# A change to a kernel

A Trainium2 kernel in raw Bass. Each change is traced through the code before it is run; then its result is given, and at the end why.

## The inputs

From the reference program:

~~~python
D_MODEL = 1024
BATCH = 1
SEQ = 512
DEPTH = 2
GRID_W = 64
NA_HEADS = 8
NA_HEAD_DIM = 64
NA_WIN_ROWS = 8
NA_WIN_COLS = 16
MLA_HEADS = 8
MLA_Q_RANK = 256
MLA_KV_RANK = 128
MLA_NOPE_DIM = 64
MLA_ROPE_DIM = 32
MLA_V_DIM = 64
ROPE_THETA = 10000.0
D_FF = 4 * D_MODEL
Q_BLOCK = 128
NORM_EPS = 1e-6
NA_WIDTH = NA_HEADS * NA_HEAD_DIM
MLA_WIDTH = MLA_HEADS * MLA_V_DIM
IN_SIZES = (NA_WIDTH, NA_WIDTH, NA_WIDTH, MLA_Q_RANK, MLA_KV_RANK, MLA_ROPE_DIM, 2 * D_MODEL)
IN_COLS = sum(IN_SIZES)
RPB_ROWS = 2 * NA_WIN_ROWS - 1
RPB_COLS = 2 * NA_WIN_COLS - 1
DEPTH_2 = 1
HEAD_DIM = 64
MIX_WIDTH = D_MODEL
GROUP_WIDTH = MIX_WIDTH // 4
CONV_WIDTH = 3
POOL_WINDOWS = (2, 4, 8, 16)
POOL_GROUP = GROUP_WIDTH // len(POOL_WINDOWS)
DSA_HEADS = GROUP_WIDTH // HEAD_DIM
IDX_HEADS = 8
IDX_DIM = 64
DSA_TOPK_MAX = 256
MOBA_HEADS = GROUP_WIDTH // HEAD_DIM
MOBA_BLOCK = 256
MOBA_TOPB_MAX = 3
REL_BUCKETS = 32
REL_MAX_DIST = 128
N_ATTN_HEADS = DSA_HEADS + MOBA_HEADS
def setup_inputs(seed=0):
    out = dict(first_inputs(seed))
    for name, value in second_inputs(seed + 1).items():
        if name != "x":
            out[name + "_2"] = value
    return out
def setup_inputs(seed=0):
    import zlib
    import numpy as np
    out = dict(_drawn_inputs(seed))
    spreads = {}
    factors = {'b_gate': 8.0,
     'rpb': 7.759,
     'g_q': 8.0,
     'g_kv': 3.471,
     'pool_scale_2': 3.005,
     'g_ple_2': 23.337}
    for name, (base, spread) in spreads.items():
        noise = np.random.default_rng([zlib.crc32(name.encode()), seed]).standard_normal(out[name].shape)
        drawn = base * np.exp(spread * noise) if base else spread * noise
        out[name] = __import__('jax').numpy.asarray(drawn.astype(out[name].dtype))
    for name, factor in factors.items():
        out[name] = (out[name] * factor).astype(out[name].dtype)
    return out
~~~

## The kernel

This version passes the check below. Parts that the changes do not touch are left out, as marked.

~~~python
from collections import Counter
from contextlib import ExitStack, contextmanager
import numpy as np
import concourse.bass as bass
from concourse import mybir
F32 = mybir.dt.float32
F32R = mybir.dt.float32r
I32 = mybir.dt.int32
ALU = mybir.AluOpType
ACT = mybir.ActivationFunctionType
AX = mybir.AxisListType
P = 128
D = 1024
S = 512
KT = D // P
TT = S // P
DEPTH = 2
CH = 2048
# ... lines 19 to 24 left out
C_Q, C_K, C_V, C_CQ, C_CKV, C_UQ, C_UKV = 0, 2, 4, 6, 7, 8, 9
C_GNA, C_BNA, C_GMLA, C_BMLA, C_OUT, C_FF = 10, 14, 16, 20, 22, 26
FFJ = 4
C_LAYER = C_FF + 8 * FFJ
# ... lines 29 to 36 stand in the diff
class View:
    def __init__(self, eng, made, per, entered):
        self.eng, self.made, self.per, self.entered = eng, made, per, entered
        self.n = Counter()
# ... lines 41 to 44 left out
    def value(self, name, n):
        prologue, layer, ff = self.per.get(name, (0, 0, 0))
        if self.l is not None:
            n = self.l * (layer + FFJ * ff) + (prologue + n)
        if self.j is not None:
            n = n + self.j * ff
        return n
    def next(self, name, k=1, unit=1):
        self.n[name] += k * unit
        return self.value(name, self.n[name])
    def count(self, name, k):
        return self.value(name, self.n[name] + k)
    def skip(self, name, k=1):
        self.n[name] += k
    def own(self, name):
        return self.value(name, self.p[name])
    def tick(self, name, unit=1):
        frame = 0 if self.l is None else 3 if self.last else 2 if self.j is not None else 1
        self.made[name][frame] += unit
        self.p[name] += unit
        return unit
    @contextmanager
    def layers(self):
        self.n, self.p = Counter(), Counter()
        with self.eng.Fori(0, DEPTH) as l:
            self.l = l
            yield
        self.n, self.p = Counter(), Counter()
        self.l = DEPTH
        self.last = True
    @contextmanager
    def ff(self):
        n0, p0 = Counter(self.n), Counter(self.p)
        self.eng.sem_inc(self.entered)
        with self.eng.Fori(0, FFJ) as j:
            self.j = j
            yield
        self.j = None
        self.n, self.p = n0, p0
        for name, (_, _, ff) in self.per.items():
# ... lines 85 to 95 stand in the diff
    with ExitStack() as ctx:
        def sem(name):
            return ctx.enter_context(nc.semaphore(name))
        x_in = sem("x_in")
        consts_in = sem("consts_in")
        pos_in = sem("pos_in")
        c_sig = sem("c_sig")
        ang_ready = sem("ang_ready")
        sin_done = sem("sin_done")
        vec_ready = sem("vec_ready")
        lin_full = sem("lin_full")
        lin_out = sem("lin_out")
        sq_ready = sem("sq_ready")
        sq_used = sem("sq_used")
# ... lines 110 to 140 left out
        prod_ready = sem("prod_ready")
        p_in = sem("p_in")
        dve_chain = sem("dve_chain")
# ... lines 144 to 156 stand in the diff
        w_hi = sem("w_hi")
        w_split = sem("w_split")
        mlp_entered = sem("mlp_entered")
# ... lines 160 to 167 left out
        raw = fixed("raw", [2, CH])
        whi = fixed("whi", [2, CH], F32R)
        wlo = fixed("wlo", [2, CH], F32R)
        ident = fixed("ident", [P])
        ones = fixed("ones", [P])
# ... lines 173 to 182 left out
        modf = mod[:].rearrange("p l m -> p (l m)")
# ... lines 184 to 186 left out
        cact = fixed("cact", [KT])
        modraw = fixed("modraw", [32])
# ... lines 189 to 194 left out
        arena0 = top[0]
        arena_end = nc.sbuf_usable_end
        def at(name, kb, shape, dt=F32):
# ... lines 198 to 204 stand in the diff
        posi = at("posi", 50, [S], I32)
        ang = at("ang", 52, [2, S])
        kk = at("kk", 56, [2, S])
# ... lines 208 to 213 left out
        Vo = at("Vo", 40, [3, S])
        relt = at("relt", 46, [NAH, 384])
        comb = at("comb", 58, [2, 3, 256])
# ... lines 217 to 223 stand in the diff
        craw = at("craw", 56, [3, S])
        cn_hi = at("cn_hi", 62, [3, S], F32R)
        cn_lo = at("cn_lo", 68, [3, S], F32R)
# ... lines 227 to 265 left out
        ps = ctx.enter_context(nc.psum_tensor("ps", [P, 8, 512], F32))
        B_S, B_T, B_O, B_N = 2, 4, 6, 7
# ... lines 268 to 271 left out
        na_units, mla_units, b2_units = [], [], []
# ... lines 273 to 299 left out
        def rpb_rows(l, h):
            o = a["rpb_rev"][bass.ds(l, 1), h]
            return bass.AP(tensor=o.tensor, offset=o.offset + 33, ap=[[1, 16], [48, 8], [1, 384]])
        def rel_wide(h):
            return bass.AP(tensor=relscr.tensor, offset=640 * h, ap=[[1, P], [1, S]])
        block = ctx.enter_context(nc.Block())
        @block.sync
        def _(sp):
            v = View(sp, made, per, mlp_entered)
            xv = a["x"].rearrange("o (r c) d -> (o c) r d", r=ROWS)
            for t in range(TT):
                sp.dma_start(xin[:, t, :], xv[16 * t:16 * t + 16]).then_inc(x_in, v.tick("x_in", 16))
            for dst, src in ((ident, "ident"), (ones, "ones"), (namask, "namask"), (vec1, "vec1"),
# ... lines 313 to 326 stand in the diff
                    sp.wait_ge(w_split, 2 * i + (k - 1))
                    sp.dma_start(raw[:, k, :], a["w_stream"][bass.ds(2 * i + k, 1)]
# ... lines 329 to 339 stand in the diff
            sc = nc.scalar
            def split_hi(c):
                k = c % 2
                if v.l is None:
                    n = 16 * (c // 2 + 1)
                else:
                    if v.last and c >= C2_END:
                        return
                    n = v.l * (8 * C_LAYER) + 16 * (c // 2 + 1)
                    if v.j is not None:
                        n = n + v.j * 64
                act.wait_ge(raw_landed[k], n)
                sc.activation(whi[:, k, :], raw[:, k, :], ACT.Copy).then_inc(w_hi, 1)
            def evac(i, dst, func=ACT.Copy, rows=slice(0, P), cols=S, **kw):
                act.wait_ge(lin_full, v.next("lin_full"))
                sc.activation(dst, ps[rows, i % 2, 0:cols], func, **kw).then_inc(lin_out, v.tick("lin_out"))
                act.wait_ge(lin_out, v.own("lin_out"))
                v.skip("lin_out")
            def square(t, src):
                if t >= 2:
                    act.wait_ge(sum_step, v.next("sum_step"))
                sc.activation(sq[:, t % 2, :], src, ACT.Square).then_inc(sq_ready, v.tick("sq_ready"))
                if t == KT - 1:
                    act.wait_ge(sum_step, v.next("sum_step", 2))
            def norm(n_tiles, dim, src=None, hi=None, shift=None):
                for t in range(n_tiles if src else 0):
                    if t >= 2:
                        act.wait_ge(sq_used, v.next("sq_used"))
                    sc.activation(sq[:, t % 2, :], src(t), ACT.Square).then_inc(sq_ready, v.tick("sq_ready"))
                act.wait_ge(sq_used, v.next("sq_used", min(2, n_tiles) if src else 1))
                sc.activation(std[:], ps[:, B_N, :], ACT.Sqrt, bias=eps[:, 0:1],
                              scale=1.0 / dim).then_inc(std_ready, v.tick("std_ready"))
                act.wait_ge(std_ready, v.own("std_ready"))
                for t in range(n_tiles if hi else 0):
                    act.wait_ge(scaled_ready, v.next("scaled_ready"))
                    if shift is None:
                        ins = sc.activation(hi(t), tmp[:, t % 2, :], ACT.Copy)
                    else:
# ... lines 378 to 384 stand in the diff
                    if i < len(units):
                        w = units[i]["n"]
                        biased = units[i]["bias"] is not None
                        act.wait_ge(max_ready, v.count("max_ready", i + 1))
                        src = sb[:, i % 2, 0:w] if biased else ps[:, B_S + i % 2, 0:w]
                        sc.activation(p[:, i % 4, 0:w], src, ACT.Exp, bias=nmax[:, i % 4, :],
                                      scale=-1.0 if biased else 1.0,
                                      accum_out=rsum[:, i % 4, :]).then_inc(exp_done, v.tick("exp_done"))
                    u = i - 3
                    if 0 <= u < len(units):
                        w = units[u]["n"]
                        act.wait_ge(pt_full, v.count("pt_full", u + 1))
                        if u >= 2:
                            act.wait_ge(pv_done, v.count("pv_done", u - 1))
                        sc.activation(pt[:, u % 2, 0:w], ps[:, B_T + u % 2, 0:w],
                                      ACT.Copy).then_inc(pt_copied, v.tick("pt_copied"))
                    u = i - 4
                    if units is b2_units and u >= 0 and u % 8 == 7:
                        act.wait_ge(pv_done, v.count("pv_done", u + 1))
                        sc.activation(act_hi[:, (6, 7, 4, 5)[u // 8], :], ps[:, B_O, :],
                                      ACT.Copy).then_inc(o_hi, v.tick("o_hi"))
# ... lines 406 to 415 stand in the diff
                v.skip("pv_done", len(units))
                act.wait_ge(o_copied, v.next("o_copied", len(units) // 8))
            act.wait_ge(consts_in, v.next("consts_in", 8, 16))
            sc.activation(csig[:], cT[:], ACT.Sigmoid).then_inc(c_sig, v.tick("c_sig"))
            act.wait_ge(c_sig, v.own("c_sig"))
            act.wait_ge(ang_ready, v.next("ang_ready"))
            sc.activation(sinT[:], ang[:, 0, :], ACT.Sin)
            sc.activation(cosT[:], ang[:, 1, :], ACT.Sin).then_inc(sin_done, v.tick("sin_done"))
            act.wait_ge(sin_done, v.own("sin_done"))
            for t in range(KT):
                evac(t, x[:, t, :])
# ... lines 427 to 429 left out
            with v.layers():
                act.wait_ge(vec_ready, v.next("vec_ready"))
# ... lines 432 to 464 left out
                for t in range(4):
                    act.wait_ge(lin_full, v.next("lin_full"))
# ... lines 467 to 474 left out
                for t in range(4):
                    evac(n, rraw[:, t, :], scale=96 ** -0.5)
                    n += 1
                split_hi(C_UQ + 2)
                for t in range(4):
                    act.wait_ge(lin_full, v.next("lin_full"))
                    b = ps[:, n % 2, :]
# ... lines 482 to 484 left out
                    v.skip("lin_out")
                    n += 1
                for t in range(TT):
                    evac(n, Vm[:, t, :])
# ... lines 489 to 495 stand in the diff
                        sc.activation(os_hi[:, t, :], (o_na, o_mla)[br][:, t, :], ACT.Copy).then_inc(osplit_hi, v.tick("osplit_hi"))
                        act.wait_ge(osplit_hi, v.own("osplit_hi"))
                    for c in range(4):
                        for i in range(2):
                            t = 2 * c + i
                            k = V_BG + 8 * br + t
                            evac(n, gsig[:, t, :], ACT.Sigmoid, bias=cur[:, k:k + 1])
# ... lines 503 to 525 left out
                act.wait_ge(vec2_ready, v.next("vec2_ready"))
# ... lines 527 to 559 left out
            act.wait_ge(lin_full, v.next("lin_full"))
            sc.activation(relrow[0:8, P - 1:P - 1 + S], ps[0:8, 0, :], ACT.Copy).then_inc(lin_out, v.tick("lin_out"))
# ... lines 562 to 619 left out
            for c in range(H2T):
                act.wait_ge(lin_full, v.next("lin_full"))
                sc.activation(std[:], ps[:, n % 2, :], ACT.Sigmoid)
                sc.activation(sq[:, 0, :], ps[:, n % 2, :], ACT.Copy).then_inc(lin_out, v.tick("lin_out"))
# ... lines 624 to 628 left out
                act.wait_ge(prod_ready, v.next("prod_ready"))
                sc.activation(h2_hi[:, c, :], tmp[:, c % 2, :], ACT.Copy).then_inc(hi_ready, v.tick("hi_ready"))
                act.wait_ge(hi_ready, v.own("hi_ready"))
            for t in range(KT):
                act.wait_ge(half_used, v.next("half_used"))
                split_hi(C2_DOWN + 2 * t + 2)
                act.wait_ge(lin_full, v.next("lin_full"))
                sc.activation(fraw[:, t, :], ps[:, n % 2, :], ACT.Copy).then_inc(lin_out, v.tick("lin_out"))
# ... lines 637 to 641 left out
            act.dma_start(pin[:], a["p_2"].rearrange("a o (t p) d -> p (a o t) d", p=P)).then_inc(p_in, v.tick("p_in", 16))
# ... lines 643 to 661 left out
            for t in range(TT):
# ... lines 663 to 665 left out
                act.dma_start(out.rearrange("o (t p) d -> t (o p) d", p=P)[t], outb[:, t, :]).then_inc(fin_out, v.tick("fin_out", 16))
            act.wait_ge(fin_out, v.next("fin_out", TT, 16))
        @block.vector
        def _(dve):
            v = View(dve, made, per, mlp_entered)
            ve = nc.vector
            def chain(ins):
                ins.then_inc(dve_chain, v.tick("dve_chain"))
                dve.wait_ge(dve_chain, v.own("dve_chain"))
            def low(dst, src, hi, done):
                ve.tensor_tensor(dst, src, hi.bitcast(F32), ALU.subtract).then_inc(sems[done], v.tick(done))
                dve.wait_ge(sems[done], v.own(done))
            def norm(n_tiles, src, scale, hi, lo, shift=None):
                dve.wait_ge(std_ready, v.next("std_ready"))
                chain(ve.reciprocal(rstd[:], std[:]))
                for t in range(n_tiles + 1):
                    if t < n_tiles:
                        ve.scalar_tensor_tensor(tmp[:, t % 2, :], src(t), scale(t), rstd[:],
                                                         ALU.mult, ALU.mult).then_inc(scaled_ready, v.tick("scaled_ready"))
# ... lines 685 to 695 left out
            def add_square(t):
                dve.wait_ge(sq_ready, v.next("sq_ready"))
# ... lines 698 to 701 left out
                ins.then_inc(sum_step, v.tick("sum_step"))
                dve.wait_ge(sum_step, v.own("sum_step"))
            def norm_add(src, w0):
                dve.wait_ge(std_ready, v.next("std_ready"))
                chain(ve.reciprocal(rstd[:], std[:]))
                for t in range(KT):
# ... lines 708 to 710 left out
                    ve.tensor_tensor(x[:, t, :], x[:, t, :], tmp[:, t % 2, :],
                                     ALU.add).then_inc(x_ready, v.tick("x_ready"))
# ... lines 713 to 736 left out
            def attend(units, p, sb, obuf):
                for i in range(len(units) + 4):
                    if i < len(units):
                        u = units[i]
                        n = u["n"]
                        if units is na_units and i % TT == 0:
                            bias_tables(u["head"])
                        dve.wait_ge(s_full, v.count("s_full", i + 1))
                        src = ps[:, B_S + i % 2, 0:n]
                        if u["sel"] is not None:
                            chain(ve.tensor_tensor(sb[:, i % 2, 0:n], src, u["sel"], ALU.add))
                            src = sb[:, i % 2, 0:n]
                        if u["bias"] is not None:
                            dve.sem_inc(bias_step, v.tick("bias_step"))
                            ins = ve.tensor_tensor_reduce(
                                out=sb[:, i % 2, 0:n], in0=src, in1=u["bias"], scale=-1.0,
                                scalar=-TAKEN, op0=ALU.add, op1=ALU.min, accum_out=nmax[:, i % 4, :])
                        else:
                            ins = ve.tensor_reduce(nmax[:, i % 4, :], src, AX.X, ALU.max, negate=True)
                        ins.then_inc(max_ready, v.tick("max_ready"))
                    w = i - 2
                    if 0 <= w < len(units):
                        n = units[w]["n"]
                        dve.wait_ge(exp_done, v.count("exp_done", w + 1))
                        chain(ve.reciprocal(rinv[:, w % 4, :], rsum[:, w % 4, :]))
                        ve.tensor_scalar(p[:, w % 4, 0:n], p[:, w % 4, 0:n], rinv[:, w % 4, :], None,
                                         ALU.mult).then_inc(p_ready, v.tick("p_ready"))
                    w = i - 4
                    if w >= 0 and w % 8 == 7:
                        dve.wait_ge(pv_done, v.count("pv_done", w + 1))
                        if units is b2_units:
                            dve.wait_ge(o_hi, v.next("o_hi"))
                            t = (6, 7, 4, 5)[w // 8]
                            low(act_lo[:, t, :], ps[:, B_O, :], act_hi[:, t, :], "o_copied")
                        else:
                            ve.tensor_copy(obuf[:, w // 8, :], ps[:, B_O, :]).then_inc(
                                o_copied, v.tick("o_copied"))
                    if units is b2_units and i < 16:
                        for m in range(3 * i, 3 * i + 3):
                            topk_round(m)
                dve.wait_ge(o_copied, v.own("o_copied"))
                v.skip("s_full", len(units))
                v.skip("exp_done", len(units))
# ... lines 780 to 786 stand in the diff
                                 posi[:].rearrange("p (r c) -> p c r", r=ROWS)))
            chain(ve.tensor_scalar(ang[:, 0, :], kk[:, 0, :], invf[:, 0:1], None, ALU.mult))
            big = 12582912.0
            chain(ve.tensor_scalar(kk[:, 0, :], ang[:, 0, :], 0.5 / np.pi, 0.0, ALU.mult, ALU.add))
            chain(ve.tensor_scalar(kk[:, 1, :], ang[:, 0, :], 0.5 / np.pi, 0.25, ALU.mult, ALU.add))
            chain(ve.tensor_scalar(kk[:], kk[:], big, None, ALU.add))
            chain(ve.tensor_scalar(kk[:], kk[:], big, None, ALU.subtract))
# ... lines 794 to 797 left out
            for c in (c1, c2, c3):
                chain(ve.scalar_tensor_tensor(ang[:], kk[:], -c, ang[:], ALU.mult, ALU.add))
            chain(ve.tensor_scalar(ang[:, 1, :], ang[:, 1, :], float(np.pi / 2), None, ALU.add))
            chain(ve.tensor_scalar(ang[:], ang[:], -3.1415925, 3.1415925, ALU.max, ALU.min))
            ve.tensor_scalar(ang[:, 0, :], ang[:, 0, :], invf[:, 1:2], None, ALU.mult).then_inc(ang_ready, v.tick("ang_ready"))
# ... lines 803 to 813 stand in the diff
                                     mod[:, bass.ds(v.l, 1), 0:16].rearrange("p o m -> p (o m)")))
                ins = ve.scalar_tensor_tensor(scl[:, 0, :], cur[:, M_SCA:M_SCA + 8], 1.0,
                                              cur[:, V_GMIX:V_GMIX + 8], ALU.add, ALU.mult)
                ins.then_inc(vec_ready, v.tick("vec_ready"))
                dve.wait_ge(vec_ready, v.own("vec_ready"))
                dve.wait_ge(vec_ready, v.next("vec_ready"))
# ... lines 820 to 823 left out
                v.skip("lin_out", 16)
                attend(na_units, p_sb, s_sb, o_na)
                v.skip("lin_out", 2)
# ... lines 827 to 856 left out
                ve.scalar_tensor_tensor(scl[:, 1, :], cur[:, M_SCM:M_SCM + 8], 1.0,
                                        cur[:, V_GMLP:V_GMLP + 8], ALU.add,
                                        ALU.mult).then_inc(vec2_ready, v.tick("vec2_ready"))
                dve.wait_ge(vec2_ready, v.own("vec2_ready"))
# ... lines 861 to 882 left out
                def residual():
                    for t in range(KT + 1):
                        if t < KT:
                            dve.wait_ge(lin_out, v.next("lin_out"))
                            ve.tensor_tensor(x[:, t, :], x[:, t, :], ybuf[:, t % 2, :],
                                             ALU.add).then_inc(x_ready, v.tick("x_ready"))
# ... lines 889 to 895 left out
                with v.ff():
                    for t in range(KT + 1):
                        if t < KT:
                            dve.wait_ge(lin_out, v.next("lin_out"))
                            ve.tensor_tensor(squ[:, t % 2, :], rel_u[:, t % 2, :],
                                                      rel_u[:, t % 2, :], ALU.mult).then_inc(square_ready, v.tick("square_ready"))
# ... lines 902 to 909 left out
            for t in range(KT):
                if t >= 2:
                    dve.wait_ge(permuted, v.next("permuted"))
                ve.scalar_tensor_tensor(tmp[:, t % 2, :], x[:, t, :],
                                                 vec2[:, W_GF + t:W_GF + t + 1], rstd[:],
                                                 ALU.mult, ALU.mult).then_inc(scaled_ready, v.tick("scaled_ready"))
# ... lines 916 to 925 left out
            for t in range(2):
# ... lines 927 to 933 left out
                ve.tensor_tensor(zc[:, t, :], ct[:, 1, :], zc[:, 4 + t, :], ALU.mult).then_inc(ya_ready, v.tick("ya_ready"))
# ... lines 935 to 979 left out
            for c in range(H2T):
                dve.wait_ge(lin_out, v.next("lin_out", 2))
                chain(ve.tensor_tensor(tmp[:, c % 2, :], sq[:, 0, :], std[:], ALU.mult))
                ve.tensor_tensor(tmp[:, c % 2, :], tmp[:, c % 2, :], sq[:, 1, :], ALU.mult).then_inc(prod_ready, v.tick("prod_ready"))
                dve.wait_ge(prod_ready, v.own("prod_ready"))
# ... lines 985 to 997 left out
            for t in range(KT):
                dve.wait_ge(lin_out, v.next("lin_out"))
                chain(ve.tensor_tensor(pg[:, t, :], pg[:, t, :], ybuf[:, t % 2, :], ALU.mult))
                ve.tensor_tensor(x[:, t, :], x[:, t, :], pg[:, t, :], ALU.add).then_inc(x_ready, v.tick("x_ready"))
                dve.wait_ge(x_ready, v.own("x_ready"))
        @block.tensor
        def _(pe):
            v = View(pe, made, per, mlp_entered)
            te = nc.tensor
            def bank(n):
                if v.n["lin_out"] >= 1:
                    pe.wait_ge(lin_out, v.count("lin_out", -1))
                v.skip("lin_out")
                return ps[:, n % 2, :]
            def chunk(c):
# ... lines 1013 to 1015 left out
                pe.wait_ge(w_split, n)
# ... lines 1017 to 1024 left out
            def linear(n, c, tiles, kts, cols, src, wait=None, each=None):
# ... lines 1026 to 1029 left out
                if wait is not None and tiles == 2:
                    b = [bank(n), bank(n + 1)]
                    for k in range(kts):
                        pe.wait_ge(sems[wait], v.next(wait))
                        for i in range(2):
                            ins = part(b[i], i, k)
                            if k == kts - 1:
                                ins.then_inc(lin_full, v.tick("lin_full"))
                    return n + tiles
                for i in range(tiles):
                    b = bank(n + i)
                    for k in range(kts):
                        if i == 0 and wait is not None:
                            pe.wait_ge(sems[wait], v.next(wait))
                        ins = part(b, i, k)
                    ins.then_inc(lin_full, v.tick("lin_full"))
                return n + tiles
            def by_token(n, c, kts, cols, src, width):
                wh, wl = chunk(c)
                for t in range(TT):
                    b = bank(n + t)
                    for k in range(kts):
                        o = k * cols + (cols - width)
# ... lines 1053 to 1056 left out
                    ins.then_inc(lin_full, v.tick("lin_full"))
                return n + TT
            def norm(n_tiles):
                for t in range(n_tiles):
                    pe.wait_ge(sq_ready, v.next("sq_ready"))
                    te.matmul(ps[:, B_N, :], ones[:], sq[:, t % 2, :], start=(t == 0),
                              stop=(t == n_tiles - 1)).then_inc(sq_used, v.tick("sq_used"))
            def norm_x(steps=KT):
                pe.wait_ge(sum_step, v.next("sum_step", steps))
# ... lines 1066 to 1072 stand in the diff
                        if i >= 2:
# ... lines 1074 to 1091 stand in the diff
                        if w >= 2:
                            pe.wait_ge(pt_copied, v.count("pt_copied", w - 1))
                        for b_ in range(units[w]["n"] // P):
                            ins = te.transpose(ps[:, B_T + w % 2, P * b_:P * b_ + P],
                                               p[:, w % 4, P * b_:P * b_ + P], ident[:])
                        ins.then_inc(pt_full, v.tick("pt_full"))
                    w = i - 4
                    if w >= 0:
                        u = units[w]
                        if w % 8 == 0 and w:
                            pe.wait_ge(o_copied, v.count("o_copied", w // 8))
                        pe.wait_ge(pt_copied, v.count("pt_copied", w + 1))
                        r = 64 * (u["head"] % 2)
                        o = ps[r:r + 64, B_O, P * u["t"]:P * u["t"] + P]
                        nb = u["n"] // P
                        for b_ in range(nb):
                            ins = te.matmul(o, u["v"][b_], pt[:, w % 2, P * b_:P * b_ + P],
                                            start=(b_ == 0), stop=(b_ == nb - 1))
                        ins.then_inc(pv_done, v.tick("pv_done"))
                for name in ("exp_done", "p_ready", "pt_copied"):
                    v.skip(name, len(units))
                pe.wait_ge(o_copied, v.next("o_copied", len(units) // 8))
            pe.wait_ge(consts_in, v.next("consts_in", 8, 16))
            pe.wait_ge(x_in, v.next("x_in", TT, 16))
            for t in range(KT):
                b = bank(t)
# ... lines 1118 to 1136 stand in the diff
                n = linear(0, C_Q, 2, KT, 256, h, wait="act_ready")
                for c in range(C_Q + 1, C_V):
                    n = linear(n, c, 2, KT, 256, h)
                for c in (C_V, C_V + 1):
# ... lines 1141 to 1147 stand in the diff
                norm(2)
                norm(1)
                cn = lambda k: (cn_hi[:, k, :], cn_lo[:, k, :])
                n = linear(n, C_UQ, 8, 2, 1024, cn, wait="act_ready")
                pe.wait_ge(act_ready, v.next("act_ready"))
                ckv = lambda k: (cn_hi[:, 2, :], cn_lo[:, 2, :])
                n = linear(n, C_UKV, 4, 1, 1024, ckv)
# ... lines 1155 to 1161 stand in the diff
                    for c in range(4):
                        n = linear(n, (C_GNA, C_GMLA)[br] + c, 2, KT, 256, h)
                    for c in range(2):
# ... lines 1165 to 1179 left out
            te.matmul(ps[0:8, 0, :], relT[0:32, :], onehot[0:32, 0:S], start=True, stop=True).then_inc(lin_full, v.tick("lin_full"))
# ... lines 1181 to 1193 left out
            ins.then_inc(lin_full, v.tick("lin_full"))
# ... lines 1195 to 1198 left out
            for t in range(2):
                b = bank(n)
                te.matmul(b, poolw[:, t, :], zc[:, 6 + t, :], start=True, stop=True).then_inc(lin_full, v.tick("lin_full"))
# ... lines 1202 to 1219 left out
            for t in range(KT):
                b = bank(n)
                for half in range(2):
# ... lines 1223 to 1229 left out
                    if half == 0:
                        ins.then_inc(half_used, v.tick("half_used"))
                ins.then_inc(lin_full, v.tick("lin_full"))
# ... lines 1233 to 1235 left out
            pe.wait_ge(p_in, v.next("p_in", 1, 16))
            for t in range(2):
# ... lines 1238 to 1240 left out
                ins.then_inc(lin_full, v.tick("lin_full"))
# ... lines 1242 to 1247 left out
            for t in range(TT):
                for k in range(2):
# ... lines 1250 to 1253 left out
                    ins.then_inc(lin_full, v.tick("lin_full"))
                    n += 1
    return made
def host_constants():
# ... lines 1258 to 1260 left out
    ones = np.ones((P, P), f32)
# ... lines 1262 to 1284 left out
def chunks(w, cols):
    k, n = w.shape
    c = w.reshape(k // P, P, n // cols, cols).transpose(2, 1, 0, 3).reshape(n // cols, P, -1)
    return np.pad(c, ((0, 0), (0, 0), (0, CH - c.shape[2])))
def columns(v):
    return v.reshape(-1, P).T
def kernel(**inputs):
# ... lines 1292 to 1294 left out
    stream, vec1 = [], []
    for l in range(DEPTH):
# ... lines 1297 to 1312 left out
        for j in range(FFJ):
            stream += [chunks(i["w_ff1"][l][:, D * j:D * j + D], 256),
                       chunks(i["w_ff2"][l][D * j:D * j + D], 256)]
        vec1.append(np.concatenate([columns(i[k][l]) for k in ("g_mix", "g_mlp", "b_gate", "g_q", "g_kv")], 1))
# ... lines 1317 to 1319 left out
    for k in (0, 1, 2, 3, 4, 5, 10, 11, 7):
        stream.append(chunks(part(k), 256))
    stream.append(chunks(np.concatenate([part(8), part(8), part(9), np.zeros((D, 120), w.dtype)], 1), 256))
    stream += [chunks(part(6), 256), chunks(part(12), 256), chunks(i["w_out_2"][0], 256)]
    gu = i["w_gate_up_2"][0].reshape(D, 2, H2T, P).transpose(0, 2, 1, 3).reshape(D, -1)
    stream.append(chunks(gu, 256))
    down = chunks_down(i["w_down_2"][0])
# ... lines 1327 to 1333 stand in the diff
    poolw = np.zeros((P, 2, P), np.float32)
    for k in range(4):
        r = slice(64 * (k % 2), 64 * (k % 2) + 64)
        poolw[r, k // 2, r] = i["pool_w_2"][0, k]
    vec2 = np.concatenate([columns(v) for v in (
# ... lines 1339 to 1346 stand in the diff
    arrays = {k: np.ascontiguousarray(v) for k, v in arrays.items()}
    counts = {}
    for final in (False, True):
        nc = bacc.Bacc("TRN2", target_bir_lowering=False, num_devices=1)
        aps = {k: nc.dram_tensor("in_" + k, v.shape, mybir.dt.from_np(v.dtype), kind="ExternalInput").ap()
               for k, v in arrays.items()}
        out = nc.dram_tensor("out", (1, S, D), F32, kind="ExternalOutput").ap()
        made = build(nc, counts, aps, out)
        counts = {k: (m[0], m[1], m[2]) for k, m in made.items()}
    r = run_bass_kernel_spmd(nc, [{"in_" + k: v for k, v in arrays.items()}], core_ids=[0])
    return r.results[0]["out"]
def chunks_down(w):
    c = w.reshape(2, 11, P, KT, P).transpose(3, 0, 2, 1, 4).reshape(2 * KT, P, 11 * P)
    return np.pad(c, ((0, 0), (0, 0), (0, CH - 11 * P)))
~~~

## The check

Each version is built for the chip and then run in the instruction-level simulator with its race detector on. The run must end, and the outputs must be finite and agree with the reference within bounds. A version can fail by a data race, a semaphore race, a deadlock, NaN or inf, wrong values, a read of memory that it has not written, or a refusal by the build. The simulator fills memory that was never written with NaN and refuses most reads of bytes that still belong to an earlier tile.

## Change 1, to the kernel above

~~~diff
--- before.py
+++ after.py
@@ -29,8 +29,8 @@
 C2_Z, C2_VI, C2_OUT, C2_GU, C2_DOWN, C2_PG, C2_PP, C2_END = 0, 10, 13, 17, 39, 55, 59, 60
 H2T = 22
 N_CHUNK = DEPTH * C_LAYER + C2_END
-ADA_PRO = 16
-ADA_LAY = 32
+ADA_PRO = 4
+ADA_LAY = 4
 V_GMIX, V_GMLP, V_BG, V_GQ, V_GKV, NV1 = 0, 8, 16, 32, 34, 35
 W_GF, W_PRE, W_PS, W_CW, W_MPOST, W_FPRE, W_FPOST, W_PLE, NV2 = 0, 8, 16, 18, 24, 32, 40, 48, 56
 M_SHA, M_SCA, M_GA, M_SHM, M_SCM, M_GM = (NV1 + 8 * i for i in range(6))
@@ -85,11 +85,11 @@
             self.n[name] += FFJ * ff
             self.p[name] += FFJ * ff
 SIGNALS = """
-x_in consts_in pos_in c_sig ang_ready sin_done vec_ready lin_full lin_out sq_ready sq_used
+ada2_seen x_in consts_in pos_in c_sig ang_ready sin_done vec_ready lin_full lin_out sq_ready sq_used
 std_ready scaled_ready hi_ready act_ready x_ready vodd_in bias_in s_full max_ready exp_done
 p_ready pt_full pt_copied pv_done o_copied permuted rope_done osplit_hi osplit_ready merged_ready
 square_ready small2_in rel_ready rel_out wide_in ix_full ix_relu ix_used ya_ready pool_d o_hi
-prod_ready p_in dve_chain fin_out sum_step ada2_used vec2_ready half_used bias_step
+prod_ready p_in dve_chain fin_out sum_step ada2_used acc_ready vec2_ready half_used bias_step
 """.split()
 def build(nc, per, a, out):
     made = {n: [0, 0, 0, 0] for n in SIGNALS}
@@ -144,13 +144,17 @@
         fin_out = sem("fin_out")
         sems = dict(osplit_ready=osplit_ready, act_ready=act_ready, o_copied=o_copied)
         raw_landed = [sem(f"raw_landed{k}") for k in range(2)]
-        ada_landed = [sem(f"ada_landed{k}") for k in range(4)]
+        ada_landed = [sem(f"ada_landed{k}") for k in range(KT)]
         ada2_landed = [sem(f"ada2_landed{k}") for k in range(2)]
         ada_used = sem("ada_used")
+        ada_sum = sem("ada_sum")
         ada_full = sem("ada_full")
         ada_taken = sem("ada_taken")
+        cact_ready = sem("cact_ready")
         sum_step = sem("sum_step")
+        ada2_seen = sem("ada2_seen")
         ada2_used = sem("ada2_used")
+        acc_ready = sem("acc_ready")
         vec2_ready = sem("vec2_ready")
         bias_step = sem("bias_step")
         half_used = sem("half_used")
@@ -198,7 +202,8 @@
             off = arena0 + int(kb * 1024)
             assert off + 4 * int(np.prod(shape)) <= arena_end, (name, kb, arena0, arena_end)
             return nc.alloc_sbuf_tensor_at(name, [P] + shape, dt, offset=off)
-        ada = at("ada", 0, [4, CH])
+        ada = at("ada", 0, [KT, D])
+        acc = at("acc", 62, [2, D])
         xin = at("xin", 32, [TT, D])
         cT = at("cT", 49, [KT])
         csig = at("csig", 49.5, [KT])
@@ -217,7 +222,9 @@
         p_sb = at("p_sb", 64, [4, S])
         pt_sb = at("pt_sb", 72, [2, S])
         s_sb = at("s_sb", 76, [2, S])
-        ada2 = at("ada2", 80, [2, KT * P])
+        ada2 = at("ada2", 80, [2, D])
+        acc_na = at("acc_na", 8, [D])
+        acc_mla = at("acc_mla", 56, [D])
         qT = at("qT", 16, [MLAH, S])
         kT = at("kT", 32, [MLAH, S])
         Vm = at("Vm", 48, [TT, S])
@@ -313,14 +320,14 @@
                              (vec2, "vec2"), (modf, "bada"), (cT, "cT"), (invf, "invf")):
                 sp.dma_start(dst if dst is modf else dst[:], a[src]).then_inc(consts_in, v.tick("consts_in", 16))
             sp.dma_start(posi[:], a["positions"].broadcast_to((P, S))).then_inc(pos_in, v.tick("pos_in", 16))
+            for k in range(KT):
+                sp.dma_start(ada[:, k, :], a["w_ada"][k]).then_inc(ada_landed[k], 16)
             for k in range(2):
                 sp.dma_start(raw[:, k, :], a["w_stream"][k]).then_inc(raw_landed[k], 16)
-            for k in range(4):
-                sp.dma_start(ada[:, k, :], a["w_ada"][k]).then_inc(ada_landed[k], 16)
-            with sp.Fori(1, ADA_PRO // 4) as i:
-                for k in range(4):
-                    sp.wait_ge(ada_used, 4 * i + (k - 3))
-                    sp.dma_start(ada[:, k, :], a["w_ada"][bass.ds(4 * i + k, 1)]
+            with sp.Fori(1, ADA_PRO) as i:
+                for k in range(KT):
+                    sp.wait_ge(ada_used, KT * i + (k + 1 - KT))
+                    sp.dma_start(ada[:, k, :], a["w_ada"][bass.ds(KT * i + k, 1)]
                                  .rearrange("o p f -> (o p) f")).then_inc(ada_landed[k], 16)
             with sp.Fori(1, N_CHUNK // 2) as i:
                 for k in range(2):
@@ -329,11 +336,47 @@
                                  .rearrange("o p f -> (o p) f")).then_inc(raw_landed[k], 16)
         @block.gpsimd
         def _(pool):
-            with pool.Fori(0, N_CHUNK // 2) as i:
-                for k in range(2):
-                    pool.wait_ge(w_hi, 2 * i + (k + 1))
-                    nc.gpsimd.tensor_tensor(wlo[:, k, :], raw[:, k, :], whi[:, k, :].bitcast(F32),
-                                            ALU.subtract).then_inc(w_split, 1)
+            v = View(pool, made, per, mlp_entered)
+            def split_lo(c, n):
+                pool.wait_ge(w_hi, n + 1)
+                nc.gpsimd.tensor_tensor(wlo[:, c % 2, :], raw[:, c % 2, :],
+                                        whi[:, c % 2, :].bitcast(F32),
+                                        ALU.subtract).then_inc(w_split, 1)
+            def split_pairs(pairs, first):
+                with pool.Fori(0, pairs) as i:
+                    for k in range(2):
+                        split_lo(k, 2 * i + (first + k))
+            def modulation(acc, first):
+                for h in range(KT * first, KT * (first + 2)):
+                    k = h % KT
+                    pool.wait_ge(ada2_landed[h % 2], v.l * (8 * KT * ADA_LAY) + 16 * (h // 2 + 1))
+                    pool.sem_inc(ada2_seen, v.tick("ada2_seen"))
+                    if k == 0:
+                        if h > KT * first:
+                            pool.wait_ge(lin_full, v.next("lin_full"))
+                            pool.sem_inc(ada2_seen, v.tick("ada2_seen"))
+                        ins = nc.gpsimd.tensor_scalar(acc[:], ada2[:, h % 2, :], cact[:, k:k + 1],
+                                                      None, ALU.mult)
+                    else:
+                        ins = nc.gpsimd.scalar_tensor_tensor(
+                            acc[:], ada2[:, h % 2, :], cact[:, k:k + 1], acc[:], ALU.mult, ALU.add)
+                    ins.then_inc(ada2_used, v.tick("ada2_used"))
+                    pool.wait_ge(ada2_used, v.own("ada2_used"))
+                    if k == KT - 1:
+                        pool.sem_inc(acc_ready, v.tick("acc_ready"))
+            before, between = C_CQ + 2, C_UKV + 3
+            with v.layers():
+                for c in range(before):
+                    split_lo(c, v.l * C_LAYER + c)
+                v.skip("lin_full", 16)
+                modulation(acc_na, 0)
+                for c in range(before, between):
+                    split_lo(c, v.l * C_LAYER + c)
+                v.skip("lin_full", 1 + 4 + 8 + 8)
+                modulation(acc_mla, 2)
+                for c in range(between, C_LAYER):
+                    split_lo(c, v.l * C_LAYER + c)
+            split_pairs(C2_END // 2, DEPTH * C_LAYER)
         @block.scalar
         def _(act):
             v = View(act, made, per, mlp_entered)
@@ -378,7 +421,8 @@
                         ins = sc.activation(hi(t), tmp[:, t % 2, :], ACT.Identity, bias=shift(t))
                     ins.then_inc(hi_ready, v.tick("hi_ready"))
             def load_ada(h):
-                act.dma_start(ada2[:, h % 2, :], a["w_ada2"][bass.ds(v.l * ADA_LAY + h, 1)]
+                act.dma_start(ada2[:, h % 2, :],
+                              a["w_ada"][bass.ds(v.l * (KT * ADA_LAY) + (KT * ADA_PRO + h), 1)]
                               .rearrange("o p f -> (o p) f")).then_inc(ada2_landed[h % 2], 16)
             def attend(units, p, pt, sb, n=0, ada0=None):
                 for i in range(len(units) + 4):
@@ -406,10 +450,11 @@
                     if ada0 is not None and i % 2 and i < len(units):
                         h = ada0 + i // 2
                         act.wait_ge(ada2_used, v.next("ada2_used"))
-                        if h + 2 < ADA_LAY:
+                        if h + 2 < KT * ADA_LAY:
                             load_ada(h + 2)
-                        if h % 8 == 7:
-                            evac(n + (h - ada0) // 8, modraw[:, 8 * (h // 8):8 * (h // 8) + 8], cols=8)
+                    if ada0 is not None and i in (20, len(units) + 3):
+                        w = (ada0 // KT) + (i > 20)
+                        evac(n + (i > 20), modraw[:, 8 * w:8 * w + 8], cols=8)
                 act.wait_ge(pt_copied, v.own("pt_copied"))
                 v.skip("max_ready", len(units))
                 v.skip("pt_full", len(units))
@@ -489,7 +534,7 @@
                     n += 1
                 split_hi(C_UKV + 2)
                 act.wait_ge(rope_done, v.next("rope_done"))
-                attend(mla_units, p_sb, pt_sb, s_sb, n, ADA_LAY // 2)
+                attend(mla_units, p_sb, pt_sb, s_sb, n, KT * ADA_LAY // 2)
                 n += 2
                 for br in range(2):
                     for t in range(4):
@@ -780,7 +825,8 @@
                 v.skip("pv_done", len(units))
             ve.memset(eps[:], EPS)
             dve.wait_ge(c_sig, v.next("c_sig"))
-            ve.tensor_tensor(cact[:], cT[:], csig[:], ALU.mult).then_inc(ada_taken, 1)
+            ve.tensor_tensor(cact[:], cT[:], csig[:], ALU.mult).then_inc(cact_ready, 1)
+            dve.wait_ge(cact_ready, 1)
             dve.wait_ge(pos_in, v.next("pos_in", 1, 16))
             dve.wait_ge(consts_in, v.next("consts_in", 8, 16))
             chain(ve.tensor_copy(kk[:, 0, :].rearrange("p (c r) -> p c r", r=ROWS),
@@ -803,11 +849,24 @@
             dve.wait_ge(ang_ready, v.own("ang_ready"))
             for t in range(KT):
                 add_square(t)
-            with dve.Fori(0, ADA_PRO // 4) as i:
-                dve.wait_ge(ada_full, i + 1)
-                ve.tensor_tensor(modf[:, bass.ds(8 * i, 8)], ps[:, B_N, 0:8],
-                                 modf[:, bass.ds(8 * i, 8)], ALU.add).then_inc(ada_taken, 1)
-            dve.wait_ge(ada_taken, 1 + ADA_PRO // 4)
+            with dve.Fori(0, ADA_PRO // 2) as i:
+                for m in range(2):
+                    for k in range(KT):
+                        dve.wait_ge(ada_landed[k], 32 * i + (16 * m + 16))
+                        if k == 0:
+                            ins = ve.tensor_scalar(acc[:, m, :], ada[:, k, :], cact[:, 0:1], None,
+                                                   ALU.mult)
+                        else:
+                            ins = ve.scalar_tensor_tensor(acc[:, m, :], ada[:, k, :],
+                                                          cact[:, k:k + 1], acc[:, m, :],
+                                                          ALU.mult, ALU.add)
+                        ins.then_inc(ada_used, 1)
+                        dve.wait_ge(ada_used, 2 * KT * i + (KT * m + k + 1))
+                    dve.sem_inc(ada_sum, 1)
+                dve.wait_ge(ada_full, 2 * i + 2)
+                ve.tensor_tensor(modf[:, bass.ds(16 * i, 16)], ps[:, B_N, 0:16],
+                                 modf[:, bass.ds(16 * i, 16)], ALU.add).then_inc(ada_taken, 1)
+            dve.wait_ge(ada_taken, ADA_PRO // 2)
             with v.layers():
                 ve.tensor_copy(cur[:, 0:NV1], vec1[:, bass.ds(v.l, 1), :].rearrange("p o m -> p (o m)"))
                 chain(ve.tensor_copy(cur[:, NV1:NV1 + 16],
@@ -1066,7 +1125,7 @@
                 v.skip("sq_ready", steps)
                 te.matmul(ps[:, B_N, :], ones[:], ssum[:], start=True,
                           stop=True).then_inc(sq_used, v.tick("sq_used"))
-            def attend(units, p, pt, n=0, ada0=None):
+            def attend(units, p, pt, n=0, acc=None):
                 for i in range(len(units) + 4):
                     if i < len(units):
                         u = units[i]
@@ -1074,18 +1133,14 @@
                             pe.wait_ge(exp_done, v.count("exp_done", i - 1))
                         te.matmul(ps[:, B_S + i % 2, 0:u["n"]], u["q"], u["k"], start=True,
                                   stop=True).then_inc(s_full, v.tick("s_full"))
-                    if ada0 is not None and i % 2 == 0 and i < len(units):
-                        h = ada0 + i // 2
-                        if h % 8 == 0:
-                            b = bank(n + (h - ada0) // 8)
-                        pe.wait_ge(ada2_landed[h % 2], v.l * (8 * ADA_LAY) + 16 * (h // 2 + 1))
+                    if acc is not None and i in (19, len(units) + 2):
+                        w = i > 19
+                        b = bank(n + w)
+                        pe.wait_ge(acc_ready, v.next("acc_ready"))
                         for k in range(KT):
-                            ins = te.matmul(b[:, h % 8:h % 8 + 1], ada2[:, h % 2, P * k:P * k + P],
-                                            cact[:, k:k + 1], start=(k == 0), stop=(k == KT - 1))
-                        ins.then_inc(ada2_used, v.tick("ada2_used"))
-                        if h % 8 == 7:
-                            pe.wait_ge(ada2_used, v.own("ada2_used"))
-                            pe.sem_inc(lin_full, v.tick("lin_full"))
+                            ins = te.matmul(b[:, k:k + 1], acc[:, P * k:P * k + P], ones[:, 0:1],
+                                            start=True, stop=True)
+                        ins.then_inc(lin_full, v.tick("lin_full"))
                     w = i - 3
                     if 0 <= w < len(units):
                         pe.wait_ge(p_ready, v.count("p_ready", w + 1))
@@ -1118,19 +1173,15 @@
                 for k in range(TT):
                     ins = te.transpose(b[:, P * k:P * k + P], xin[:, k, P * t:P * t + P], ident[:])
                 ins.then_inc(lin_full, v.tick("lin_full"))
-            with pe.Fori(0, ADA_PRO // 4) as i:
-                pe.wait_ge(ada_taken, i + 1)
-                for k in range(4):
-                    pe.wait_ge(ada_landed[k], 16 * i + 16)
-                    for m in range(2):
-                        for kt in range(KT):
-                            ins = te.matmul(ps[:, B_N, 2 * k + m:2 * k + m + 1],
-                                            ada[:, k, 256 * kt + P * m:256 * kt + P * m + P],
-                                            cact[:, kt:kt + 1], start=(kt == 0), stop=(kt == KT - 1))
-                    ins.then_inc(ada_used, 1)
-                pe.wait_ge(ada_used, 4 * i + 4)
-                pe.sem_inc(ada_full, 1)
-            pe.wait_ge(ada_taken, 1 + ADA_PRO // 4)
+            with pe.Fori(0, ADA_PRO // 2) as i:
+                for m in range(2):
+                    pe.wait_ge(ada_sum, 2 * i + (m + 1))
+                    for k in range(KT):
+                        ins = te.matmul(ps[:, B_N, KT * m + k:KT * m + k + 1],
+                                        acc[:, m, P * k:P * k + P], ones[:, 0:1],
+                                        start=True, stop=True)
+                    ins.then_inc(ada_full, 1)
+            pe.wait_ge(ada_taken, ADA_PRO // 2)
             h = lambda k: (act_hi[:, k, :], act_lo[:, k, :])
             with v.layers():
                 norm_x(0)
@@ -1141,7 +1192,7 @@
                     n = by_token(n, c, KT, 256, h, 256)
                 pe.wait_ge(lin_out, v.count("lin_out", 0))
                 pe.wait_ge(vodd_in, v.next("vodd_in", 6, 16))
-                attend(na_units, p_sb, pt_sb, n, 0)
+                attend(na_units, p_sb, pt_sb, n, acc_na)
                 n += 2
                 n = linear(n, C_CQ, 2, KT, 256, h)
                 n = linear(n, C_CKV, 2, KT, 256, h)
@@ -1155,7 +1206,7 @@
                 n = by_token(n, C_UKV, 1, 1024, ckv, 512)
                 pe.wait_ge(lin_out, v.count("lin_out", 0))
                 pe.wait_ge(rope_done, v.next("rope_done", 2))
-                attend(mla_units, p_sb, pt_sb, n, ADA_LAY // 2)
+                attend(mla_units, p_sb, pt_sb, n, acc_mla)
                 n += 2
                 os = lambda k: (os_hi[:, k, :], os_lo[:, k, :])
                 for br in range(2):
@@ -1327,7 +1378,7 @@
     stream += [down, chunks(i["w_ple_gate_2"][0], 256), chunks(i["w_ple_proj_2"][0], 1024)]
     stream = np.concatenate(stream)
     assert stream.shape == (N_CHUNK, P, CH)
-    ada = np.concatenate(list(i["w_ada"]), 1)
+    ada = i["w_ada"].reshape(DEPTH, KT, P, 6, D).transpose(0, 3, 1, 2, 4).reshape(-1, P, D)
     rpb = np.zeros((DEPTH, NAH, 16, 48), np.float32)
     rpb[:, :, :15, 16:47] = i["rpb"]
     rpb = rpb.reshape(DEPTH, NAH, -1)[:, :, ::-1]
@@ -1339,8 +1390,7 @@
         i["g_final"], i["g_mix_pre_2"][0], i["pool_scale_2"][0], i["conv_w_2"][0].reshape(-1),
         i["g_mix_post_2"][0], i["g_ffn_pre_2"][0], i["g_ffn_post_2"][0], i["g_ple_2"][0])], 1)
     arrays = dict(
-        x=i["x"], positions=i["positions"], w_stream=stream, w_ada=chunks(ada[:, :256 * ADA_PRO], 256),
-        w_ada2=chunks(ada[:, 256 * ADA_PRO:], P)[:, :, :KT * P],
+        x=i["x"], positions=i["positions"], w_stream=stream, w_ada=ada,
         vec1=np.stack(vec1, 1), vec2=vec2,
         bada=np.concatenate([columns(i["b_ada"][l]) for l in range(DEPTH)], 1), cT=columns(i["c"]),
         rpb_rev=rpb, relT=i["rel_bias_2"].T, poolw=poolw, p_2=i["p_2"], **host_constants())
~~~

### Trace

1. Hunks in order.
 - Constants: `ADA_PRO = 4` and `ADA_LAY = 4` now count 1024-column vectors.
 - SIGNALS and semaphores: `ada2_seen`, `acc_ready`, `ada_sum`, `cact_ready`, and eight `ada_landed`.
 - Arena: `ada` [8,1024] at 0, `acc` at 62 KiB, `ada2` at 80, `acc_na` at 8, `acc_mla` at 56.
 - SP: ada loads move before raw and run in groups of KT.
 - Pool: the split loop becomes a per-layer program with `modulation`.
 - ACT: `load_ada` index, evacuations at i = 20 and 35, mla `ada0`.
 - DVE: `cact_ready`, and a prologue accumulation into `acc`.
 - PE: column sums of `acc` against `ones[:, 0:1]`, in attend (i = 19, 34) and in the prologue.
 - Host: `w_ada` becomes [96, P, D] and `w_ada2` goes.

2. Layout. The host transpose gives row (l·6+m)·8+k, holding W[128k+p, mD+f]. The prologue reads rows 0..31, vectors 0..3. `load_ada` reads 32l+32+h, so rows 32..63 and 64..95; 96 in all. `cact[p,k]` is c[128k+p] by `columns`. Hence acc[p,f] sums over k, and the matmul with ones sums over p. Output column k, partition m is f = 128k+m, which is the `bada` column order. The values agree.

3. Prologue loads. Is each `ada` slot free before reload? SP waits `KT * i + (k + 1 - KT)`: 1 for i=1,k=0; 24 for i=3,k=7. DVE's count after vector v, chunk k is 8v+k+1, so for v=i-1 the same numbers. DVE waits `32 * i + (16 * m + 16)`: 16, 32, 48, 64 for the four vectors. One DMA per semaphore is in flight, so the Trainium skill's warning about two DMAs sharing a count does not bite.

4. Prologue handoff. `acc[:, m]` is completed by the wait on `ada_used`, then `dve.sem_inc(ada_sum, 1)`. PE waits 2i+m+1: 1, 2, 3, 4. DVE waits `ada_full` at 2 and 4 before reusing `acc` in the next trip. Does PE overwrite B_N in trip 1 before DVE read trip 0? The `ada_sum` value 3 follows eight later DVE instructions whose completion was waited for; the Trainium skill gives VectorE a strict FIFO, and the B_N read precedes all eight. `ada_taken` ends at 2, matching `ADA_PRO // 2` on both engines. The `cact` write is followed by DVE's own `cact_ready` wait, and the modf columns are 0..15 and 16..31.

5. PSUM columns. Eight matmuls with `start=True` hit one bank at different columns. The Trainium skill states that `first_mm` clears bits over the bank and not data, and each column is a finished one-shot sum. Nothing accumulates, so no earlier column is lost.

6. Space. `acc` covers 62–70 KiB; the prologue's printed `kk` ends at 60. `comb`, `cn_hi` and `p_sb` use that range later, after DVE has seen `ada_full` 4. `ada` and `ada2` keep their sizes (32 and 8 KiB).

7. Pool splits. `before` = 8, `between` = 12, `C_LAYER` = 58. Waits are 58l+c+1, each chunk once, and the tail starts at 116 for 60 chunks; parity is kept because 58 is even. Could Pool wait for chunk 7 while ACT is already stuck in attend? The printed `split_hi(C_UKV + 2)`, chunk 11, precedes the mla attend. The na counterpart is in left-out lines; chunk 7 fits its slot once chunk 5 is consumed, but that call is not shown.

8. Pool's `lin_full` numbers. Four Q/K chunks give 8 tiles, two V chunks give 8: 16, matching the skip. The first modulation signal is therefore 17. The next skip is 1 (second na) + 4 (CQ, CKV) + 8 (UQ) + 8 (UKV, 4 and 4) = 21, so the mla wait is 39, its first modulation result. `ada2_used` ticks left PE, and Pool owns it with `acc_ready`.

9. Is there a cycle at h=8? ACT at i=17 has done exp 17 and pt copy 14, then waits for `ada2_used` 9. Pool h=8 waits for `lin_full` 17, produced by PE at i=19. PE at i=19 needs `exp_done` 18: met by exp 17. Its i=18 work needs `p_ready` 16 (DVE trip 17) and `pt_copied` 15, the ACT copy of u=14, which is coded before the ada wait. `acc_ready` needs h=7, loaded by ACT at i=11. PE reaches its matmul, Pool continues, and ACT evacuates at i=20. The cycle opens with no trip to spare. The second result is at PE 34, ACT 35, after h=15 was waited for at ACT 31.

10. ada2 traffic. For h=0,1,…,31 Pool waits 256l+16(h//2+1); each slot receives 16 loads of 16 per layer, 256. ACT reloads slot h%2 only after `ada2_used` for h, and stops at h+2 = 32. Pool waits for its own completion after every step, which the Trainium skill asks for across Pool instructions. The in-place `acc` has identical input and output addresses; both operands are in SBUF, with no PSUM on Pool.

11. New buffers. `acc_na` at 8–12 KiB: first write follows w_hi for chunk 7, past the previous layer; users of 8 KiB in na are in left-out lines. `acc_mla` at 56–60 overlaps `craw` 56–62. Pool waits for w_hi of chunk 11, coded after the Vm evacuations, whose inputs come from finished norms of craw, so craw is dead. Vm ends at 56, and p_sb starts at 64. The address of `rraw`, which rope may still read then, is not printed. Second overwrite of each accumulator waits for `lin_full`; DVE and PE reuse later lies behind the ACT evacuation.

12. ACT's evac index is n and n+1, and modraw offsets are 0, 8, 16, 24 as before. PE's `bank(n + w)` claims the same banks, 0/1, unused by S, T, O. DVE's `lin_out` skip of 2 after the na attend still holds.

13. Weighing: values, counts and the tight ACT–Pool–PE handoff all close. The riskiest new access is Pool's first write of `acc_mla` over `craw`, ordered by `pool.wait_ge(w_hi, n + 1)` for chunk 11; a remaining doubt is the unprinted neighbours at 8 and 56 KiB. The forecast is a pass.

Verdict before the run: it passes the check (chance of passing: 77 in 100).

### Result

The version was refused by the build.

~~~text
ValueError: I-333: Engine Pool is invalid for TensorScalarPtr instruction. Must be DVE. A scalar_tensor_tensor runs only on the Vector engine (DVE), and the compiler refuses the program. Use nc.vector.scalar_tensor_tensor
  line 1404, in kernel: made = build(nc, counts, aps, out)
  line 337, in build: @block.gpsimd
  line 372, in _: modulation(acc_na, 0)
  line 361, in modulation: ins = nc.gpsimd.scalar_tensor_tensor(
~~~

## Trying a fix

The message says that `scalar_tensor_tensor`, built as TensorScalarPtr, is refused on Pool and runs only on DVE. Its frames name line 361, reached from `modulation(acc_na, 0)` at line 372. Change 1 set this off by moving the accumulation to `nc.gpsimd`. At h = 0, k is 0 and `nc.gpsimd.tensor_scalar` was built without complaint; h = 1 is the first to take the `else` branch. Steps 8 to 10 followed counts and ports, not whether the engine has the instruction. A repair has to form `ada2 * cact + acc` from instructions that Pool takes: a scale, then an add, with a completion wait between them. The scale can work in place, since ACT reloads a slot only after `ada2_used`. Moving the sums to DVE would undo the division of work. The prologue's other `scalar_tensor_tensor` is already on `ve`.

~~~diff
--- before.py
+++ after.py
@@ -359,6 +359,8 @@
                                                       None, ALU.mult)
                     else:
-                        ins = nc.gpsimd.scalar_tensor_tensor(
-                            acc[:], ada2[:, h % 2, :], cact[:, k:k + 1], acc[:], ALU.mult, ALU.add)
+                        nc.gpsimd.tensor_scalar(ada2[:, h % 2, :], ada2[:, h % 2, :], cact[:, k:k + 1],
+                                                None, ALU.mult).then_inc(ada2_seen, v.tick("ada2_seen"))
+                        pool.wait_ge(ada2_seen, v.own("ada2_seen"))
+                        ins = nc.gpsimd.tensor_tensor(acc[:], ada2[:, h % 2, :], acc[:], ALU.add)
                     ins.then_inc(ada2_used, v.tick("ada2_used"))
                     pool.wait_ge(ada2_used, v.own("ada2_used"))
~~~

Pool already builds `tensor_scalar` with a `cact` column and `tensor_tensor`, so the refusal should go. `ada2_seen` is ticked only by Pool, and `v.own` counts both its `sem_inc` calls and the 28 new increments per layer. `ada2_used` keeps one tick per chunk, so ACT's waits hold. No space is added. The main risk is a fault that the refusal hid: neighbours of `acc_na` and `acc_mla` are not all printed, and the run was never simulated. Chance of passing: 72 in 100.

The patched version passed the check.

The run confirms that Pool accepts the scale and the separate add, and that the new order and values pass; the patched version was not run on a chip. The patch cures the fault for the check. It gives up the single-instruction multiply and add and the slot's unscaled content, which no printed line needs again. No other printed place needs mending. The neighbours of `acc_na` and `acc_mla` that the forecast doubted raised no fault.

## Why change 1 failed

A `scalar_tensor_tensor` runs only on the Vector engine; the rule comes from the build's message. Before the change these sums were matmuls on the TensorE, and each printed `scalar_tensor_tensor` was issued through `ve`, so the rule never came into play. The scale and the add that replace it each use a kind of instruction that Pool accepts, and the wait between them orders the add after the scaled values.

On a chip. The build refuses this version, so no program exists and nothing reaches a chip.

The trace in hindsight. Step 10 went wrong. It passed the accumulation with "both operands are in SBUF, with no PSUM on Pool", as if an instruction whose operands Pool can reach were one that Pool can issue. The printed code gave grounds for doubt: every printed `scalar_tensor_tensor` of the kernel before the change is called through `ve`, while the only compute printed under `block.gpsimd` was `tensor_tensor`. The printed code could only raise the question; the message states the restriction.

Step 13 then called the write of `acc_mla` over `craw` the riskiest access and forecast a pass; it weighed values, counts, ordering and space, but not which engine may issue each instruction. Step 2 has a slip that did not matter: it calls `cact[p,k]` c itself, while the code multiplies `cT` by `csig`; the index, and so the layout, is as it says. Step 10 also gives the GPSIMD page's rule for waits across Pool instructions more widely than that page words it: its text concerns an instruction that reads partitions which a different core wrote, while here every operand starts at partition 0 and each core reads what it wrote itself; the Bass page separately calls same-engine waits often required, so the waits are no mistake, and this changes nothing in the verdict. Recounted, these numbers hold: 96 rows of `w_ada`, `ada_used` waits of 1 and 24, the `lin_full` signals 17 and 39, and 256 per layer on each `ada2_landed`. Step 9's handoff also holds on the printed lines, and the patched version ran through it without a deadlock.

To carry over. When a change moves arithmetic onto the Pool engine, check each instruction kind as well as its operands: a `scalar_tensor_tensor` is refused there, while `tensor_scalar` and `tensor_tensor` were accepted in this case.
